# A change to a kernel

A Trainium2 kernel in Tile. Each change is traced through the code before it is run; then its result is given, and at the end why.

## The inputs

From the reference program:

~~~python
D_MODEL = 1024
BATCH = 1
SEQ = 512
DEPTH = 2
N_MIXERS = 2
N_A = (DEPTH + 1) // 2
N_B = DEPTH // 2
A_HEADS = 16
A_QK_DIM = 64
A_V_DIM = 64
A_KV_RANK = 256
IDX_HEADS = 8
IDX_DIM = 64
TOPK_MAX = 256
A_SPLITS = [A_HEADS * A_QK_DIM,
            A_HEADS * A_QK_DIM + A_KV_RANK,
            A_HEADS * A_QK_DIM + A_KV_RANK + IDX_HEADS * IDX_DIM,
            A_HEADS * A_QK_DIM + A_KV_RANK + IDX_HEADS * IDX_DIM + IDX_DIM]
A_IN = A_SPLITS[-1] + IDX_HEADS
B_HEADS = 8
B_HEAD_DIM = 64
B_QK = 2 * B_HEADS * B_HEAD_DIM
B_IN = 3 * B_QK
REL_BUCKETS = 32
REL_MAX_DIST = 128
BIAS_HEADS = A_HEADS
D_FF = 4 * D_MODEL
Q_BLOCK = 128
LN_EPS = 1e-5
NEG = -1e30
DN_ALPHA = (2 * DEPTH) ** 0.25
DN_BETA = (8 * DEPTH) ** -0.25
kernel_name = "hybrid_dsa_diffattn_deepnorm_adaln"
_drawn_inputs = setup_inputs
def setup_inputs(seed: int = 0) -> dict:
    key = jax.random.key(seed)
    ks = jax.random.split(key, 20)
    nrm = lambda k, shape, s: jax.random.normal(k, shape, jnp.float32) * s
    D = D_MODEL
    b_w_in = nrm(ks[10], (N_B, D, B_IN), D ** -0.5)
    b_w_in = b_w_in.at[..., 2 * B_QK:].multiply(DN_BETA)
    return {
        'x': nrm(ks[0], (BATCH, SEQ, D), 1.0),
        'c': nrm(ks[1], (BATCH, D), 1.0),
        'rel_bias': nrm(ks[2], (REL_BUCKETS, BIAS_HEADS), 0.5),
        'ada_w': nrm(ks[3], (DEPTH, D, 6 * D), 0.1 * D ** -0.5),
        'ada_b': nrm(ks[4], (DEPTH, 6 * D), 0.01),
        'ln_g': 1.0 + nrm(ks[5], (DEPTH, 2, D), 0.02),
        'ln_b': nrm(ks[6], (DEPTH, 2, D), 0.02),
        'a_w_in': nrm(ks[7], (N_A, D, A_IN), D ** -0.5),
        'a_kv_norm': 1.0 + nrm(ks[8], (N_A, A_KV_RANK), 0.02),
        'a_w_uk': nrm(ks[9], (N_A, A_HEADS, A_QK_DIM, A_KV_RANK), A_KV_RANK ** -0.5),
        'a_w_uv': nrm(ks[11], (N_A, A_HEADS, A_KV_RANK, A_V_DIM), DN_BETA * A_KV_RANK ** -0.5),
        'a_w_o': nrm(ks[12], (N_A, A_HEADS * A_V_DIM, D), DN_BETA * (A_HEADS * A_V_DIM) ** -0.5),
        'b_w_in': b_w_in,
        'b_lambda': nrm(ks[13], (N_B, 4, B_HEAD_DIM), 0.1),
        'b_subln': 1.0 + nrm(ks[14], (N_B, 2 * B_HEAD_DIM), 0.02),
        'b_w_o': nrm(ks[15], (N_B, B_QK, D), DN_BETA * B_QK ** -0.5),
        'mlp_w1': nrm(ks[16], (DEPTH, D, D_FF), D ** -0.5),
        'mlp_w2': nrm(ks[17], (DEPTH, D_FF, D), DN_BETA * D_FF ** -0.5),
    }
def setup_inputs(seed=0):
    import zlib
    import numpy as np
    out = dict(_drawn_inputs(seed))
    spreads = {}
    factors = {'ada_b': 3.547, 'a_kv_norm': 8.0, 'b_lambda': 8.0, 'b_subln': 8.0}
    for name, (base, spread) in spreads.items():
        noise = np.random.default_rng([zlib.crc32(name.encode()), seed]).standard_normal(out[name].shape)
        drawn = base * np.exp(spread * noise) if base else spread * noise
        out[name] = __import__('jax').numpy.asarray(drawn.astype(out[name].dtype))
    for name, factor in factors.items():
        out[name] = (out[name] * factor).astype(out[name].dtype)
    return out
~~~

## The kernel

This version passes the check below. Parts that the changes do not touch are left out, as marked.

~~~python
import math
from contextlib import ExitStack
import numpy as np
import concourse.bass as bass
import concourse.tile as tile
from concourse import mybir
from concourse.masks import make_identity
from concourse._compat import with_exitstack
F32 = mybir.dt.float32
F32R = mybir.dt.float32r
AF = mybir.ActivationFunctionType
ALU = mybir.AluOpType
PSUM = bass.MemoryType.PSUM
DRAM = bass.MemoryType.DRAM
P = 128
S = 512
D = 1024
DC = D // P
NT = S // P
DFF = 4096
HEADS = 16
HD = 64
# ... lines 23 to 25 left out
EPS = 1e-5
# ... lines 27 to 29 left out
ALPHA = 4 ** 0.25
# ... lines 31 to 52 left out
def hybrid_kernel(
# ... lines 54 to 56 left out
    a_w_in, a_kv_norm, a_w_uk, a_w_uv, a_w_o,
    b_w_in, b_lambda, b_subln, b_w_o, mlp_w1, mlp_w2,
    c_oh, c_causal, c_sel,
    out,
):
# ... lines 62 to 64 left out
    cp = ctx.enter_context(tc.tile_pool(name="const", bufs=1))
    wp = ctx.enter_context(tc.tile_pool(name="weights", bufs=6))
    hp = ctx.enter_context(tc.tile_pool(name="acts", bufs=1))
    pg = ctx.enter_context(tc.tile_pool(name="pages", bufs=1))
    tp = ctx.enter_context(tc.tile_pool(name="temps", bufs=2))
    ps = ctx.enter_context(tc.tile_pool(name="psum", bufs=1, space=PSUM))
    dr = ctx.enter_context(tc.tile_pool(name="scratch", bufs=1, space=DRAM))
    uid = [0]
    def nm(s):
        uid[0] += 1
        return f"{s}_{uid[0]}"
    GB = {"pg": 26, "rq": 8, "vo": 8}
    def page(dt=F32, tag="pg"):
        return pg.tile([P, 512], dt, tag=tag, name=nm(tag), bufs=GB[tag])
    TB = {"neg": 2, "ex": 5, "pt": 3, "bm": 3, "hk": 3}
    def temp(tag, dt=F32):
        return tp.tile([P, 512], dt, tag=tag, name=nm(tag), bufs=TB[tag])
    def small(shape, tag, bufs=4):
        return tp.tile(shape, F32, tag=tag, name=nm(tag), bufs=bufs)
    PB = {"d": 2, "l": 2, "t": 2, "o": 2}
    def bank(tag):
        return ps.tile([P, 512], F32, tag=tag, name=nm("ps" + tag), bufs=PB[tag])
    cyc = [0]
    def wide_bank():
        tag = ("d", "d", "l", "l", "o", "o")[cyc[0] % 6]
        cyc[0] += 1
        return bank(tag)
    def f(ap):
        return ap.bitcast(F32)
    def raw(shape, src, bufs=3):
        n = shape[0] * shape[1]
        t = wp.tile([P, 1024], F32, tag="raw", name=nm("raw"), bufs=bufs)
        v = t[:, :n].rearrange("p (a b) -> p a b", a=shape[0])
        nc.sync.dma_start(v, src)
        return v
    def split_sb(src, H, L, eng):
        nc.scalar.copy(H, src)
        eng.tensor_tensor(out=L, in0=src, in1=f(H), op=ALU.subtract)
    turn = [0]
    def wpiece(shape, src, eng=None):
        if eng is None:
            turn[0] += 1
            eng = nc.gpsimd if turn[0] % 2 else nc.vector
        n = shape[0] * shape[1]
        r = raw(shape, src)
        H = wp.tile([P, 1024], F32R, tag="wh", name=nm("wh"))
        L = wp.tile([P, 1024], F32R, tag="wl", name=nm("wl"))
        Hv = H[:, :n].rearrange("p (a b) -> p a b", a=shape[0])
        Lv = L[:, :n].rearrange("p (a b) -> p a b", a=shape[0])
        nc.scalar.copy(Hv, r)
        cuts = ((0, shape[0]),)
        if eng is nc.gpsimd and shape[0] > 1:
            cuts = ((0, shape[0] // 2), (shape[0] // 2, shape[0]))
        for a, b in cuts:
            eng.tensor_tensor(out=Lv[:, a:b], in0=r[:, a:b], in1=f(Hv[:, a:b]), op=ALU.subtract)
        return Hv, Lv
# ... lines 121 to 124 left out
    ident = cp.tile([P, P], F32, name="ident")
# ... lines 126 to 128 left out
    mhalf = cp.tile([P, 1], F32, name="mhalf")
# ... lines 130 to 152 left out
    subl = cp.tile([P, 1], F32, name="subl")
# ... lines 154 to 163 left out
    sil = cp.tile([P, 8], F32, name="sil")
    sig = cp.tile([P, 8], F32, name="sig")
    nc.scalar.activation(sig, c_col, AF.Exp, scale=-1.0)
# ... lines 167 to 169 left out
    silrep = cp.tile([P, 8, 32], F32, name="silrep")
    nc.vector.tensor_copy(silrep, sil.unsqueeze(2).to_broadcast([P, 8, 32]))
    modc = cp.tile([P, 2, 6, 8], F32, name="modc")
    def abcv(l, v):
        return abc[:, 48 * l + 8 * v : 48 * l + 8 * v + 8]
    hT = None
    def new_hT():
        H = hp.tile([P, 8, 512], F32R, tag="hth", name=nm("hth"))
        L = hp.tile([P, 8, 512], F32R, tag="htl", name=nm("htl"))
        return H, L
# ... lines 180 to 195 left out
    def input_mod(kc):
# ... lines 197 to 199 left out
        for part in range(2):
            src = srcs[part]
# ... lines 202 to 215 left out
    def input_chunk(kc):
        tb = bank("t")
# ... lines 218 to 276 left out
    nc.vector.tensor_tensor(out=lpr.rearrange("o (a d) -> o a d", a=2), in0=lv[:, :, 0, :], in1=lv[:, :, 1, :],
                            op=ALU.mult)
    lsum = small([1, 4], "lsum", 1)
    nc.vector.tensor_reduce(out=lsum[:, 0:2], in_=lpr.rearrange("o (a d) -> o a d", a=2), axis=mybir.AxisListType.X,
                            op=ALU.add)
    nc.scalar.activation(lsum[:, 0:2], lsum[:, 0:2], AF.Exp)
    nc.vector.tensor_tensor(out=lsum[:, 2:3], in0=lsum[:, 1:2], in1=lsum[:, 0:1], op=ALU.subtract)
    nc.vector.tensor_scalar(out=lsum[:, 3:4], in0=lsum[:, 2:3], scalar1=-LAM_INIT, scalar2=None, op0=ALU.add)
    lps = bank("t")
    nc.tensor.matmul(lps[:, 0:1], ones[0:1, :], lsum[:, 3:4], start=True, stop=True)
    neglam = cp.tile([P, 1], F32, name="neglam")
    nc.vector.tensor_copy(neglam, lps[:, 0:1])
    def denseT(o, w, act, toks=((0, 512),), nk=DC, wsl=slice(0, P)):
        for t0, t1 in toks:
# ... lines 291 to 302 stand in the diff
        else:
            nc.scalar.activation(t[a], o[a], AF.Copy, scale=scale)
# ... lines 305 to 315 stand in the diff
    def rstd_of(var, scale, tag):
        r = small([P, 1], tag)
# ... lines 318 to 361 stand in the diff
                yield
        o = bank("t")
        for j in range(4):
            nc.tensor.matmul(o[32 * j : 32 * j + 32, :], ones[:, 0:32], acc[j], start=True, stop=True,
# ... lines 366 to 375 stand in the diff
                nc.tensor.matmul(o[:, P * m : P * (m + 1)], g1[:, 4 * h + m : 4 * h + m + 1].to_broadcast([P, P]), ident,
# ... lines 377 to 389 stand in the diff
            nc.vector.bn_stats(out=st[:, h, :], in_=R[h])
# ... lines 391 to 400 stand in the diff
            res.append(pr)
        return res
    def next_coeffs(l, s, ml, vsh, vsc):
        A = small([P, 8], "nxa", 2)
        B = small([P, 8], "nxb", 2)
        nc.vector.scalar_tensor_tensor(out=A, in0=modc[:, ml, vsc, :], scalar=1.0, in1=lng(l, s), op0=ALU.add, op1=ALU.mult)
        nc.vector.scalar_tensor_tensor(out=B, in0=modc[:, ml, vsc, :], scalar=1.0, in1=lnb(l, s), op0=ALU.add, op1=ALU.mult)
        nc.vector.tensor_tensor(out=B, in0=B, in1=modc[:, ml, vsh, :], op=ALU.add)
        return A, B
    def to_hT(R, i, A, B, hT):
        for h in range(2):
            tb = bank("t")
            for m in range(4):
                nc.tensor.transpose(tb[:, P * m : P * (m + 1)], R[h][:, P * m : P * (m + 1)], ident)
            v = temp("bm")
            for m in range(4):
                k = 4 * h + m
                nc.scalar.activation(v[:, P * m : P * (m + 1)], tb[:, P * m : P * (m + 1)], AF.Identity,
                                     scale=A[:, k : k + 1], bias=B[:, k : k + 1])
            vv = v.rearrange("p (m t) -> p m t", m=4)
            split_sb(vv, hT[0][:, 4 * h : 4 * h + 4, P * i : P * (i + 1)], hT[1][:, 4 * h : 4 * h + 4, P * i : P * (i + 1)],
                     nc.vector)
    def finish(R, i, ln, coef, hT):
        mv, r = ln_stats(R)
        if coef is None:
            for h in range(2):
                nc.vector.scalar_tensor_tensor(out=R[h], in0=R[h], scalar=mv[:, 0:1], in1=ln[0][h], op0=ALU.subtract,
                                               op1=ALU.mult)
                nc.vector.scalar_tensor_tensor(out=R[h], in0=R[h], scalar=r, in1=ln[1][h], op0=ALU.mult, op1=ALU.add)
                nc.sync.dma_start(out[P * i : P * (i + 1), 512 * h : 512 * (h + 1)], R[h])
            return
        for h in range(2):
            nc.vector.tensor_scalar(out=R[h], in0=R[h], scalar1=mv[:, 0:1], scalar2=r, op0=ALU.subtract, op1=ALU.mult)
        to_hT(R, i, coef[0], coef[1], hT)
# ... lines 435 to 444 stand in the diff
            return [wpiece((2, 512), w[:, 2 * q : 2 * q + 2, 512 * h : 512 * (h + 1)], engs[h]) for q in range(nk // 2)]
        def step(pcs, o, i, k):
            a = act(k)
            al = (a[0][:, P * i : P * (i + 1)], a[1][:, P * i : P * (i + 1)])
            wr = (pcs[k // 2][0][:, k % 2, :], pcs[k // 2][1][:, k % 2, :])
            nc.tensor.matmul(o, al[1], wr[0], start=(k == 0), stop=False)
            nc.tensor.matmul(o, al[0], wr[1], start=False, stop=False)
            nc.tensor.matmul(o, al[0], wr[0], start=False, stop=(k == nk - 1))
        pcs = pieces(0)
        os = [bank(t) if t else wide_bank() for t in tags]
        for k in range(nk):
            for i, o in zip(lead, os):
# ... lines 457 to 471 stand in the diff
            for k in range(nk):
# ... lines 473 to 492 stand in the diff
        hks = {}
        def prepare(p):
            hk = temp("hk")
            base = tbd[0:1, 0:1]
            nc.sync.dma_start(hk.rearrange("q (h g) -> q h g", h=2),
                              bass.AP(tensor=base.tensor, offset=base.offset + 2 * p * 384,
                                      ap=[[1, P], [384, 2], [1, 256]]))
            hks[p] = hk
            qk[p] = {}
            yield from make(p, qk[p])
        def score(it):
            p, i, m = it
            q, (kh, kl) = qk[p][m]
            W = P * (i + 1)
            h = 2 * p + m
            lp = bank("l")
            nc.tensor.matmul(lp[:, 0:W], q[:, P * i : P * (i + 1)], kl[:, 0:W], start=True, stop=False)
            nc.tensor.matmul(lp[:, 0:W], q[:, P * i : P * (i + 1)], kh[:, 0:W], start=False, stop=True)
            neg = temp("neg")
            mx = small([P, 2], "mx")
            hk = hks[p]
# ... lines 514 to 525 left out
            if mask is not None and i > 0:
                bm = temp("bm")
# ... lines 528 to 534 left out
            e = temp("ex")
            nc.scalar.activation(e[:, 0:W], neg[:, 0:W], AF.Exp, bias=mx[:, 0:1], scale=-1.0, accum_out=sums[:, m : m + 1])
            return e
        def transposed(e, i, on_act):
            W = P * (i + 1)
            tb = bank("t")
            for j in range(i + 1):
                nc.tensor.transpose(tb[:, P * j : P * (j + 1)], e[:, P * j : P * (j + 1)], ident)
            t = temp("pt")
            if on_act:
                nc.scalar.copy(t[:, 0:W], tb[:, 0:W])
            else:
                nc.vector.tensor_copy(t[:, 0:W], tb[:, 0:W])
            return t
        es = {}
        for p in pairs[:depth]:
            for _ in prepare(p):
# ... lines 552 to 578 stand in the diff
                            op0=ALU.mult)
    iw_ps = bank("t")
    for i in range(1, NT):
        nc.tensor.transpose(iw_ps[:, 8 * i : 8 * i + 8], iwT[64:72, P * i : P * (i + 1)], ident[64:72, 64:72])
    iw = cp.tile([P, 32], F32, name="iw")
    nc.vector.tensor_copy(iw[:, 8:32], iw_ps[:, 8:32])
    iq = [qstack(iq_ps[h // 2], h % 2, 1.0, "rq") for h in range(IDXH)]
    ck_ps = []
    wck = [wpiece((4, RANK), w_in_v[:, 4 * q : 4 * q + 4, 1024:1280], nc.gpsimd) for q in range(2)]
    for i in range(NT):
        if i % 2 == 0:
            ckb = bank("d")
        o = ckb[:, 256 * (i % 2) : 256 * (i % 2) + 256]
        for k in range(DC):
# ... lines 593 to 596 left out
            nc.tensor.matmul(o, al[0], wr[0], start=False, stop=(k == DC - 1))
        ck_ps.append(o)
    work = {}
    for i in range(1, NT):
        W = P * (i + 1)
# ... lines 602 to 608 stand in the diff
            r = temp("neg")
            nc.scalar.activation(r[:, 0:W], lp[:, 0:W], AF.Relu)
            s = iw[:, 8 * i + h : 8 * i + h + 1]
            if h == 0:
                nc.vector.tensor_scalar(out=acc[:, 0:W], in0=r[:, 0:W], scalar1=s, scalar2=None, op0=ALU.mult)
            else:
                nc.vector.scalar_tensor_tensor(out=acc[:, 0:W], in0=r[:, 0:W], scalar=s, in1=acc[:, 0:W],
                                               op0=ALU.mult, op1=ALU.add)
        nc.vector.tensor_tensor(out=acc[:, P * i : W], in0=acc[:, P * i : W], in1=causal, op=ALU.add)
    ckH = [page(F32R) for _ in range(2)]
    ckL = [page(F32R) for _ in range(2)]
    ct_ps = [bank("t"), bank("t")]
    for i in range(NT):
        cs = temp("ex")
        ss = small([P, 1], "ckss")
        nc.scalar.activation(cs[:, 256:512], ck_ps[i], AF.Square, accum_out=ss)
        r = rstd_of(ss, 1.0 / RANK, "ckr")
        nc.vector.tensor_scalar(out=cs[:, 0:256], in0=ck_ps[i], scalar1=r, scalar2=None, op0=ALU.mult)
        for q in range(2):
            nc.tensor.transpose(ct_ps[q][:, P * i : P * (i + 1)], cs[:, P * q : P * (q + 1)], ident)
    for q in range(2):
        v = temp("bm")
        nc.vector.tensor_scalar(out=v, in0=ct_ps[q], scalar1=kvn[:, q : q + 1], scalar2=None, op0=ALU.mult)
# ... lines 632 to 641 stand in the diff
                wr = (wuv[q][0][:, 512 * h : 512 * (h + 1)], wuv[q][1][:, 512 * h : 512 * (h + 1)])
# ... lines 643 to 663 stand in the diff
            for _ in range(TOPK // 8):
                m8 = small([P, 8], "m8")
                nc.vector.max(out=m8, in_=w[:, 0:W])
                nc.vector.match_replace(out=w[:, 0:W], in_to_replace=m8, in_values=w[:, 0:W], imm_value=TAKEN)
            nc.vector.tensor_scalar(out=w[:, 0:W], in0=w[:, 0:W], scalar1=-2e38, scalar2=NEG, op0=ALU.is_gt, op1=ALU.mult)
    a_state = {}
    oA = {}
    def make_a(p, dst):
        uk = tp.tile([P, RANK], F32, tag="uk", name=nm("uk"))
        nc.sync.dma_start(uk, a_w_uk[0, 2 * p : 2 * p + 2].rearrange("h d r -> (h d) r"))
        wq = wpiece((8, P), w_in_v[:, :, P * p : P * (p + 1)], nc.gpsimd)
        o = bank("d")
        for k in range(DC):
# ... lines 677 to 683 stand in the diff
        uH = tp.tile([P, RANK], F32R, tag="uh", name=nm("uh"))
        uL = tp.tile([P, RANK], F32R, tag="ul", name=nm("ul"))
        split_sb(tb[:, 0:RANK], uH, uL, nc.vector)
        yield
        o = bank("d")
# ... lines 689 to 696 stand in the diff
        r = small([P, 1], "rs")
        nc.vector.reciprocal(r, sums[:, m : m + 1])
        nc.vector.tensor_scalar(out=e[:, 0:W], in0=e[:, 0:W], scalar1=r, scalar2=None, op0=ALU.mult)
        t = transposed(e, i, True)
        a_state[p, i, m] = t
        if i == 0 and m == 0:
            a_state["o", p] = bank("o")
        if m == 1:
            o = a_state["o", p]
            for j in range(i + 1):
                for mm in range(2):
                    h = 2 * p + mm
# ... lines 709 to 755 stand in the diff
                r = temp("neg")
                nc.scalar.activation(r, o, AF.Relu)
                a = temp("ex")
                nc.vector.scalar_tensor_tensor(out=a, in0=o, scalar=0.0, in1=r, op0=ALU.max, op1=ALU.mult)
# ... lines 760 to 765 stand in the diff
                c0 = 1024 * q + P * n
                w = wpiece((8, P), w1[:, :, c0 : c0 + P])
                o = wide_bank()
                if q == 0 and n < 4:
                    ws.append(w)
                    os.append(o)
                    denseT(o, w, hT, ((0, 256),))
                    if n == 3:
                        for m in range(4):
                            denseT(os[m], ws[m], hT, ((256, 512),))
                            act(os[m])
                else:
# ... lines 778 to 789 stand in the diff
                    finish(R[i], i, ln, coef, nT)
            wo = out_proj(w2[:, 8 * q : 8 * q + 8, :], lambda k: aT[k], 8, (0, 1, 2, 3), (None,) * 4,
                          (None, nc.vector if q == 3 else None))
# ... lines 793 to 803 stand in the diff
                n += 1
                if n % 6:
                    yield
    hT = mlp(0, mT, (0, 1), lambda: next_coeffs(0, 1, 1, 0, 1), next_mod())
    wb = b_w_in[0].rearrange("(k p) n -> p k n", p=P)
    V = [[None] * 4 for _ in range(NT)]
    pcs = [wpiece((2, 512), wb[:, 2 * q : 2 * q + 2, 2048:2560], nc.gpsimd) for q in range(4)]
    for i in range(NT):
        o = wide_bank()
        for k in range(DC):
# ... lines 814 to 817 left out
            nc.tensor.matmul(o, al[0], wr[0], start=False, stop=(k == DC - 1))
        t = page()
        nc.scalar.copy(t, o)
        V[i][0], V[i][1] = t[:, 0:256], t[:, 256:512]
    vpg = {}
    def make_v(g):
        w = [wpiece((4, 256), wb[:, 4 * q : 4 * q + 4, 2048 + 256 * g : 2048 + 256 * (g + 1)], nc.gpsimd) for q in range(2)]
        for i in range(NT):
            if i % 2 == 0:
                ob = bank("d")
            if g % 2 == 0:
                vpg[i] = page()
            o = ob[:, 256 * (i % 2) : 256 * (i % 2) + 256]
            for k in range(DC):
                al = (hT[0][:, k, P * i : P * (i + 1)], hT[1][:, k, P * i : P * (i + 1)])
                wr = (w[k // 4][0][:, k % 4, :], w[k // 4][1][:, k % 4, :])
                nc.tensor.matmul(o, al[1], wr[0], start=(k == 0), stop=False)
                nc.tensor.matmul(o, al[0], wr[1], start=False, stop=False)
                nc.tensor.matmul(o, al[0], wr[0], start=False, stop=(k == DC - 1))
# ... lines 837 to 843 stand in the diff
        wk = wpiece((8, P), wb[:, :, D + P * p : D + P * (p + 1)], nc.gpsimd)
        qo = bank("d")
        for k in range(DC):
            mm3(qo, (wq[0][:, k, :], wq[1][:, k, :]), (hT[0][:, k, :], hT[1][:, k, :]), k == 0, k == DC - 1)
            if k % 2:
                yield
        q = [qstack(qo, m, HD ** -0.5) for m in range(2)]
        ko = bank("d")
        for k in range(DC):
            mm3(ko, (wk[0][:, k, :], wk[1][:, k, :]), (hT[0][:, k, :], hT[1][:, k, :]), k == 0, k == DC - 1)
            if k % 2 and k < DC - 1:
                yield
        for m in range(2):
            dst[m] = (q[m], kstack(ko, m))
        if 0 < p < 5:
            if p % 2:
                vgen[0] = make_v(2 + p // 2)
            for _ in range(2):
# ... lines 862 to 864 left out
    def pv_b(p, i, m, es, sums, transposed):
        if m == 0:
            return
        W = P * (i + 1)
# ... lines 869 to 872 left out
        nc.vector.scalar_tensor_tensor(out=s, in0=sums[:, 0:1], scalar=neglam, in1=r[:, 1:2], op0=ALU.mult, op1=ALU.mult)
        nc.vector.scalar_tensor_tensor(out=e0[:, 0:W], in0=e1[:, 0:W], scalar=s, in1=e0[:, 0:W], op0=ALU.mult, op1=ALU.add)
        t = transposed(e0, i, i % 2 == 0)
        if i == 0:
            b_state["o", p] = bank("o")
            b_state["s", p] = small([P, 4], "bsum")
        nc.vector.tensor_copy(b_state["s", p][:, i : i + 1], sums[:, 0:1])
        o = b_state["o", p][:, P * i : P * (i + 1)]
        for j in range(i + 1):
# ... lines 882 to 913 stand in the diff
_CONSTS = {'bucket_onehot': _bucket_onehot, 'causal_tile': _causal_tile, 'row_picker': _row_picker}
_OUTS = [((1, S, D), 'float32')]
def kernel(**inputs):
# ... lines 917 to 919 left out
    from concourse import mybir as _mybir
    from concourse.bass_utils import run_bass_kernel_spmd as _run
    nc = _bacc.Bacc("TRN2", target_bir_lowering=False, num_devices=1, dynamic_dma_scratch_size=1024)
    arrays, args = {}, []
    for name in _INS + list(_CONSTS):
        a = _np.ascontiguousarray(inputs[name]) if name in inputs else _CONSTS[name]()
        arrays[f"in_{name}_dram"] = a
        args.append(nc.dram_tensor(f"in_{name}_dram", a.shape, _mybir.dt.from_np(a.dtype), kind="ExternalInput").ap())
    for i, (shape, dtype) in enumerate(_OUTS):
        dt = _mybir.dt.from_np(_np.dtype(dtype))
        args.append(nc.dram_tensor(f"out_{i}_dram", shape, dt, kind="ExternalOutput").ap())
# ... lines 931 to 935 left out
~~~

## The check

Each version is built for the chip and then run in the instruction-level simulator with its race detector on. The run must end, and the outputs must be finite and agree with the reference within bounds. A version can fail by a data race, a semaphore race, a deadlock, NaN or inf, wrong values, a read of memory that it has not written, or a refusal by the build. The simulator fills memory that was never written with NaN and refuses most reads of bytes that still belong to an earlier tile. Tile gives a tile its slot at its first write; tiles of one tag take their slots in the order in which the code first writes them, while other ready work may be reordered; a deadlock over slots is found when the kernel is built.

## Change 1, to the kernel above

~~~diff
--- before.py
+++ after.py
@@ -291,12 +291,12 @@
             for k in range(nk):
                 mm3(o[:, t0:t1], (w[0][:, k, wsl], w[1][:, k, wsl]), (act[0][:, k, t0:t1], act[1][:, k, t0:t1]),
                     k == 0, k == nk - 1)
-    def qstack(o, par, scale, tag="pg", eng=None):
+    def qstack(o, par, scale, tag="pg", sb=None):
         t = page(F32R, tag)
         a, b = slice(64 * par, 64 * par + 64), slice(64 - 64 * par, 128 - 64 * par)
-        if eng is not None:
-            nc.scalar.copy(t[a], o[a])
-            eng.tensor_tensor(out=t[b], in0=o[a], in1=f(t[a]), op=ALU.subtract)
+        if sb is not None:
+            nc.scalar.copy(t[a], sb[a])
+            nc.gpsimd.tensor_tensor(out=t[b], in0=sb[a], in1=f(t[a]), op=ALU.subtract)
         elif scale == 1.0:
             nc.scalar.copy(t[a], o[a])
             nc.vector.tensor_tensor(out=t[b], in0=o[a], in1=f(t[a]), op=ALU.subtract)
@@ -305,11 +305,15 @@
             nc.vector.scalar_tensor_tensor(out=t[b], in0=o[a], scalar=scale, in1=f(t[a]), op0=ALU.mult,
                                            op1=ALU.subtract)
         return t
-    def kstack(o, par):
+    def kstack(o, par, sb=None):
         kh, kl = page(F32R), page(F32R)
         a, b = slice(64 * par, 64 * par + 64), slice(64 - 64 * par, 128 - 64 * par)
-        nc.scalar.copy(kh[a], o[a])
-        nc.vector.tensor_tensor(out=kl[a], in0=o[a], in1=f(kh[a]), op=ALU.subtract)
+        if sb is not None:
+            nc.scalar.copy(kh[a], sb[a])
+            nc.gpsimd.tensor_tensor(out=kl[a], in0=sb[a], in1=f(kh[a]), op=ALU.subtract)
+        else:
+            nc.scalar.copy(kh[a], o[a])
+            nc.vector.tensor_tensor(out=kl[a], in0=o[a], in1=f(kh[a]), op=ALU.subtract)
         nc.sync.dma_start(f(kh[b]), f(kh[a]))
         nc.sync.dma_start(f(kl[b]), f(kl[a]))
         return kh, kl
@@ -318,44 +322,53 @@
         nc.gpsimd.tensor_scalar(out=r, in0=var, scalar1=scale, scalar2=EPS, op0=ALU.mult, op1=ALU.add)
         nc.gpsimd.tensor_tensor(out=r, in0=r, in1=mhalf, op=ALU.pow)
         return r
-    def ada_pe(l, va, vb):
+    def ada_pe(l, va, vb=None):
         res = []
         o = []
-        def step(k):
-            if k == 0:
+        n = DC if vb is not None else DC // 2
+        def step(s):
+            if s == 0:
                 o.append(bank("o"))
-            src = []
             for j in range(4):
-                t = page(tag="rq")
-                c0 = D * (va, va, vb, vb)[j] + 512 * (j % 2)
+                if vb is not None:
+                    k, c0 = s, D * (va, vb)[j // 2] + 512 * (j % 2)
+                else:
+                    k, c0 = 2 * s + j % 2, D * va + 512 * (j // 2)
+                t = page(tag="vo")
                 nc.sync.dma_start(t, ada_w[l, P * k : P * (k + 1), c0 : c0 + 512])
-                src.append(t)
-            for j in range(4):
-                nc.tensor.matmul(o[0][32 * j : 32 * j + 32, :], silrep[:, k, :], src[j],
-                                 start=(k == 0), stop=(k == DC - 1), tile_position=(0, 32 * j))
-            if k == DC - 1:
-                res.append(page(tag="rq"))
+                nc.tensor.matmul(o[0][32 * j : 32 * j + 32, :], silrep[:, k, :], t,
+                                 start=(s == 0), stop=(s == n - 1), tile_position=(0, 32 * j))
+            if s == n - 1:
+                res.append(page(tag="vo"))
                 nc.vector.tensor_copy(res[0], o[0])
-        return step, res
+        for s in range(n):
+            step(s)
+        ada_cols(l, va, vb, res[0])
     def ada_cols(l, va, vb, res):
         o = bank("t")
         ov = o.rearrange("p (m r) -> p m r", m=4)
         for m in range(4):
             nc.tensor.transpose(ov[:, m, :], res[:, P * m : P * (m + 1)], ident)
         for j in range(4):
-            v = (va, va, vb, vb)[j]
-            c = slice(4 * (j % 2), 4 * (j % 2) + 4)
-            nc.vector.tensor_tensor(out=modc[:, l, v, c], in0=ov[:, :, 32 * j : 32 * j + 1].rearrange("p m o -> p (m o)"),
-                                    in1=abcv(l, v)[:, c], op=ALU.add)
+            col = ov[:, :, 32 * j : 32 * j + 1].rearrange("p m o -> p (m o)")
+            if vb is not None:
+                v, h, partial = (va, vb)[j // 2], j % 2, False
+            else:
+                v, h, partial = va, j // 2, j % 2 == 1
+            c = slice(4 * h, 4 * h + 4)
+            nc.vector.tensor_tensor(out=modc[:, l, v, c], in0=col, in1=modc[:, l, v, c] if partial else abcv(l, v)[:, c],
+                                    op=ALU.add)
     def ada_dve(l, va, vb, tag):
+        vs = (va,) if vb is None else (va, vb)
         acc = [page(tag=tag) for _ in range(4)]
         for k in range(DC):
-            for n, v in enumerate((va, vb)):
+            for n, v in enumerate(vs):
                 r = raw((1, 1024), adaw[l][:, k : k + 1, D * v : D * (v + 1)])
                 for h in range(2):
-                    src, a = r[:, 0, 512 * h : 512 * (h + 1)], acc[2 * n + h]
-                    if k == 0:
-                        nc.vector.tensor_scalar(out=a, in0=src, scalar1=sil[:, 0:1], scalar2=None, op0=ALU.mult)
+                    src = r[:, 0, 512 * h : 512 * (h + 1)]
+                    a = acc[2 * n + h] if vb is not None else acc[2 * h + k % 2]
+                    if k == 0 or (vb is None and k == 1):
+                        nc.vector.tensor_scalar(out=a, in0=src, scalar1=sil[:, k : k + 1], scalar2=None, op0=ALU.mult)
                     else:
                         nc.vector.scalar_tensor_tensor(out=a, in0=src, scalar=sil[:, k : k + 1], in1=a,
                                                        op0=ALU.mult, op1=ALU.add)
@@ -366,10 +379,10 @@
                              tile_position=(0, 32 * j))
         nc.vector.tensor_copy(acc[0], o)
         ada_cols(l, va, vb, acc[0])
-    def gain(l, v):
+    def gain(l, v, tag="pg"):
         g1 = small([P, 8], "g1", 2)
         nc.vector.tensor_scalar(out=g1, in0=modc[:, l, v, :], scalar1=1.0, scalar2=None, op0=ALU.add)
-        g = [page(tag="vo"), page(tag="vo")]
+        g = [temp(tag) if tag in TB else page(tag=tag) for _ in range(2)]
         for h in range(2):
             o = bank("t")
             for m in range(4):
@@ -377,13 +390,10 @@
                                  start=True, stop=True)
             nc.scalar.copy(g[h], o)
         return g
-    def add_scaled(R, h, o, g, first, eng):
+    def add_scaled(R, h, o, g, eng):
         t = temp("pt")
         nc.vector.tensor_tensor(out=t, in0=o, in1=g[h], op=ALU.mult)
-        if first:
-            nc.vector.scalar_tensor_tensor(out=R[h], in0=R[h], scalar=ALPHA, in1=t, op0=ALU.mult, op1=ALU.add)
-        else:
-            eng.tensor_tensor(out=R[h], in0=R[h], in1=t, op=ALU.add)
+        eng.tensor_tensor(out=R[h], in0=R[h], in1=t, op=ALU.add)
     def ln_stats(R):
         st = small([P, 2, 6], "bnst")
         for h in range(2):
@@ -391,10 +401,10 @@
         mv = small([P, 2], "bnmv")
         nc.vector.bn_aggr(out=mv, in_=st)
         return mv, rstd_of(mv[:, 1:2], 1.0, "lnr")
-    def ln_pages(l, s):
+    def ln_pages(l, s, tag):
         res = []
         for src in (ln_g, ln_b):
-            pr = [page(tag="vo"), page(tag="vo")]
+            pr = [page(tag=tag), page(tag=tag)]
             for h in range(2):
                 nc.sync.dma_start(pr[h], src[l, s : s + 1, 512 * h : 512 * (h + 1)].partition_broadcast(P)
                                   .rearrange("q o n -> q (o n)"))
@@ -435,10 +445,15 @@
         later.append((R, ln))
     later = []
     def affine_later():
-        for R, ln in later:
+        ln = ln_pages(*later[0][1], "pg")
+        for pr in ln:
+            for t in pr:
+                nc.scalar.activation(t, t, AF.Copy, scale=ALPHA)
+        for R, _ in later:
             for h in range(2):
                 nc.gpsimd.tensor_tensor(out=R[h], in0=R[h], in1=ln[0][h], op=ALU.mult)
                 nc.gpsimd.tensor_tensor(out=R[h], in0=R[h], in1=ln[1][h], op=ALU.add)
+                yield
         later.clear()
     def out_proj(w, act, nk, lead, tags, engs):
         def pieces(h):
@@ -457,15 +472,15 @@
                 step(pcs, o, i, k)
             if k < nk - 1:
                 yield
-        R, g, first, fin = yield
+        R, g, fin = yield
         for i, o in zip(lead, os):
-            add_scaled(R[i], 0, o, g, first, nc.gpsimd)
+            add_scaled(R[i], 0, o, g, nc.gpsimd)
         for i in range(NT):
             if i not in lead:
                 o = wide_bank()
                 for k in range(nk):
                     step(pcs, o, i, k)
-                add_scaled(R[i], 0, o, g, first, nc.gpsimd)
+                add_scaled(R[i], 0, o, g, nc.gpsimd)
         pcs = pieces(1)
         if fin is None:
             os = [wide_bank() for i in range(NT)]
@@ -473,20 +488,20 @@
                 for i in range(NT):
                     step(pcs, os[i], i, k)
             for i in range(NT):
-                add_scaled(R[i], 1, os[i], g, first, nc.gpsimd)
+                add_scaled(R[i], 1, os[i], g, nc.gpsimd)
         else:
             for i in range(NT):
                 o = wide_bank()
                 for k in range(nk):
                     step(pcs, o, i, k)
-                add_scaled(R[i], 1, o, g, first, nc.vector)
+                add_scaled(R[i], 1, o, g, nc.vector)
                 if i > 0:
                     fin(i - 1)
             fin(NT - 1)
         yield
-    def run_out(gen, R, g, first, fin):
-        gen.send((R, g, first, fin))
-    def attend(pairs, make, mask, pv, done, after, LA, early=None, depth=1):
+    def run_out(gen, R, g, fin):
+        gen.send((R, g, fin))
+    def attend(pairs, make, mask, pv, done, out, LA, early=None, depth=1):
         items = [(p, i, m) for p in pairs for i in range(NT) for m in range(2)]
         st = {}
         qk = {}
@@ -552,27 +567,39 @@
                 pass
         if early is not None:
             early()
-        ahead = None
+        ahead = iter(())
+        weights, first, tile_done = out
+        last = pairs[-1]
         for n in range(len(items) + LA):
             if n < len(items):
                 p, i, m = items[n]
                 if (i, m) == (0, 0):
-                    if p + depth <= pairs[-1] + 1:
-                        for _ in ahead or ():
-                            pass
-                        ahead = prepare(p + depth) if p + depth in pairs else after()
+                    for _ in ahead:
+                        pass
+                    if p + depth in pairs:
+                        ahead = prepare(p + depth)
+                    elif p == last:
+                        ahead = first()
                 es[items[n]] = score(items[n])
                 next(ahead, None)
+                if p >= last - 1:
+                    next(weights, None)
             if n >= LA:
                 p, i, m = items[n - LA]
                 pv(p, i, m, es, st[p, i], transposed)
                 if m == 1:
                     es.pop((p, i, 0)), es.pop((p, i, 1)), st.pop((p, i))
-                    if i == NT - 1:
-                        done(p)
+                    if p == last:
+                        if i == 0:
+                            for _ in weights:
+                                pass
+                            for _ in ahead:
+                                pass
+                        done(p, i)
+                        tile_done(i)
+                    elif i == NT - 1:
+                        done(p, None)
                         qk.pop(p)
-        for _ in ahead:
-            pass
     ik = kstack(ik_ps, 0)
     iwT = page()
     nc.vector.tensor_scalar(out=iwT[64:72, :], in0=ik_ps[64:72, :], scalar1=IDXH ** -0.5 * HD ** -0.5, scalar2=None,
@@ -602,7 +629,7 @@
         acc = page()
         work[i] = acc
         for h in range(IDXH):
-            lp = bank("l")
+            lp = bank("lo"[h // 2 % 2])
             qs = iq[h][:, P * i : P * (i + 1)]
             nc.tensor.matmul(lp[:, 0:W], qs, ik[1][:, 0:W], start=True, stop=False)
             nc.tensor.matmul(lp[:, 0:W], qs, ik[0][:, 0:W], start=False, stop=True)
@@ -632,10 +659,9 @@
         split_sb(v, ckH[q], ckL[q], nc.vector)
     wuv = [wpiece((HEADS, HD), a_w_uv[0][:, P * q : P * (q + 1), :].rearrange("h p d -> p h d"), nc.gpsimd) for q in range(2)]
     wuv = [tuple(t.rearrange("p h d -> p (h d)") for t in w) for w in wuv]
-    V = []
-    for i in range(NT):
-        row = []
-        for h in range(2):
+    V = [[None, None] for _ in range(NT)]
+    for h in range(2):
+        for i in range(NT):
             o = bank("d")
             for q in range(2):
                 al = (ckH[q][:, P * i : P * (i + 1)], ckL[q][:, P * i : P * (i + 1)])
@@ -643,21 +669,11 @@
                 nc.tensor.matmul(o, al[1], wr[0], start=(q == 0), stop=False)
                 nc.tensor.matmul(o, al[0], wr[1], start=False, stop=False)
                 nc.tensor.matmul(o, al[0], wr[0], start=False, stop=(q == 1))
-            t = page(tag="vo")
-            nc.scalar.copy(t, o)
-            row.append(t)
-        V.append(row)
-    ada1, res1 = ada_pe(0, 2, 3)
-    ada2, res2 = ada_pe(0, 4, 5)
-    def late_mod():
-        for k in range(DC):
-            ada1(k)
-        ada_cols(0, 2, 3, res1[0])
-        for k in range(DC):
-            ada2(k)
-        ada_cols(0, 4, 5, res2[0])
+            V[i][h] = page(tag="rq")
+            nc.scalar.copy(V[i][h], o)
     def topk():
-        late_mod()
+        ada_pe(0, 3, 4)
+        ada_pe(0, 2)
         for i in range(1, NT):
             W = P * (i + 1)
             w = work[i]
@@ -677,7 +693,11 @@
             mm3(o, (wq[0][:, k, :], wq[1][:, k, :]), (hT[0][:, k, :], hT[1][:, k, :]), k == 0, k == DC - 1)
             if k % 2:
                 yield
-        q = [qstack(o, m, HD ** -0.5) for m in range(2)]
+        sb = None
+        if p < 3:
+            sb = temp("bm")
+            nc.scalar.activation(sb, o, AF.Copy, scale=HD ** -0.5)
+        q = [qstack(o, m, HD ** -0.5, sb=sb) for m in range(2)]
         tb = bank("t")
         for c in range(2):
             nc.tensor.transpose(tb[:, P * c : P * (c + 1)], uk[:, P * c : P * (c + 1)], ident)
@@ -689,8 +709,11 @@
         for c in range(2):
             mm3(o, (uH[:, P * c : P * (c + 1)], uL[:, P * c : P * (c + 1)]), (ckH[c], ckL[c]), c == 0, c == 1)
             yield
+        if p < 3:
+            sb = temp("bm")
+            nc.scalar.copy(sb, o)
         for m in range(2):
-            dst[m] = (q[m], kstack(o, m))
+            dst[m] = (q[m], kstack(o, m, sb))
     def pv_a(p, i, m, es, sums, transposed):
         W = P * (i + 1)
         e = es[p, i, m]
@@ -709,47 +732,81 @@
                     nc.tensor.matmul(o[64 * mm : 64 * mm + 64, P * i : P * (i + 1)],
                                      V[j][h // 8][:, 64 * (h % 8) : 64 * (h % 8) + 64],
                                      a_state[p, i, mm][:, P * j : P * (j + 1)], start=(j == 0), stop=(j == i))
-    def done_a(p):
-        oA[p] = page(tag="rq")
-        nc.scalar.copy(oA[p], a_state["o", p])
-    def after_mixer(w, src, oT, parts):
-        def gen():
-            oT.extend(new_hT())
-            wo = out_proj(w.rearrange("(k p) n -> p k n", p=P), lambda k: (oT[0][:, k, :], oT[1][:, k, :]), 8,
-                          (0, 1, 2), ("d", "d", "o"), (nc.gpsimd, nc.vector))
-            parts.append(wo)
-            for p in range(8):
+    def done_a(p, i):
+        if p not in oA:
+            oA[p] = page(F32R, "vo")
+        c = slice(0, S) if i is None else slice(P * i, P * (i + 1))
+        nc.scalar.copy(f(oA[p][:, c]), a_state["o", p][:, c])
+    def mixer_out(w, src, R, ln_idx, prepare, mT):
+        W, oT, acc, gc = [], [], {}, []
+        def weights():
+            for k in range(8):
+                row = w[P * k : P * (k + 1)]
+                if k < 6:
+                    p = wpiece((2, 512), row.rearrange("p (a n) -> p a n", a=2), nc.gpsimd)
+                    H, L = [p[0][:, h, :] for h in range(2)], [p[1][:, h, :] for h in range(2)]
+                else:
+                    r = raw((1, 1024), row.rearrange("p (a n) -> p a n", a=1))
+                    H, L = [page(F32R) for _ in range(2)], [page(F32R) for _ in range(2)]
+                    for h in range(2):
+                        split_sb(r[:, 0, 512 * h : 512 * (h + 1)], H[h], L[h], nc.gpsimd)
+                W.append((H, L))
+                yield
+        def step(i, h, k):
+            o = acc[i, h]
+            a = [t[:, P * i : P * (i + 1)] for t in oT[k]]
+            nc.tensor.matmul(o, a[1], W[k][0][h], start=(k == 0), stop=False)
+            nc.tensor.matmul(o, a[0], W[k][1][h], start=False, stop=False)
+            nc.tensor.matmul(o, a[0], W[k][0][h], start=False, stop=(k == 7))
+        def first():
+            gc.extend(prepare())
+            acc[0, 0], acc[0, 1] = bank("d"), bank("d")
+            for p in range(7):
                 while p not in src:
                     yield
-                split_sb(src[p], oT[0][:, p, :], oT[1][:, p, :], nc.gpsimd if p % 2 else nc.vector)
-                next(wo)
+                L = src[p]
+                H = page(F32R)
+                split = nc.gpsimd if p % 2 else nc.vector
+                nc.scalar.copy(H, f(L))
+                split.tensor_tensor(out=L, in0=f(L), in1=f(H), op=ALU.subtract)
+                oT.append((H, L))
+                for h in range(2):
+                    step(0, h, p)
                 yield
-        return gen
-    oT, parts = [], []
-    attend(range(8), make_a, work, pv_a, done_a, after_mixer(a_w_o[0], oA, oT, parts), 3, topk, 2)
-    gt0 = gain(0, 2)
-    R = []
-    for i in range(NT):
-        row = []
-        for h in range(2):
-            t = page(tag="rq")
-            nc.sync.dma_start(t, x[P * i : P * (i + 1), 512 * h : 512 * (h + 1)])
-            row.append(t)
-        R.append(row)
-    ln = ln_pages(0, 0)
-    coef = next_coeffs(0, 0, 0, 3, 4)
+        def tile_done(i):
+            if i == 0:
+                oT.append((page(F32R), src[7]))
+                mT.extend(new_hT())
+            c = slice(P * i, P * (i + 1))
+            H, L = [t[:, c] for t in oT[7]]
+            nc.scalar.copy(H, f(L))
+            nc.vector.tensor_tensor(out=L, in0=f(L), in1=f(H), op=ALU.subtract)
+            if i > 0:
+                for h in range(2):
+                    acc[i, h] = bank("d")
+                for k in range(7):
+                    for h in range(2):
+                        step(i, h, k)
+            for h in range(2):
+                step(i, h, 7)
+                add_scaled(R[i], h, acc[i, h], gc[0], nc.vector if i == 3 else nc.gpsimd)
+            finish(R[i], i, ln_idx, gc[1], mT)
+        return weights(), first, tile_done
+    R = [[None, None] for _ in range(NT)]
     mT = []
-    def w_o_fin(ln, coef, mT):
-        def fin(i):
-            if not mT:
-                mT.extend(new_hT())
-            finish(R[i], i, ln, coef, mT)
-        return fin
-    run_out(parts[0], R, gt0, True, w_o_fin(ln, coef, mT))
+    def before_out_a():
+        for i in range(NT):
+            for h in range(2):
+                R[i][h] = page(tag="rq")
+                nc.sync.dma_start(R[i][h], x[P * i : P * (i + 1), 512 * h : 512 * (h + 1)])
+                nc.scalar.activation(R[i][h], R[i][h], AF.Copy, scale=ALPHA)
+        return gain(0, 2, "hk"), next_coeffs(0, 0, 0, 3, 4)
+    attend(range(8), make_a, work, pv_a, done_a, mixer_out(a_w_o[0], oA, R, (0, 0), before_out_a, mT), 3, topk, 2)
     def mlp(l, hT, ln_idx, coef_fn, side):
         w1 = mlp_w1[l].rearrange("(k p) n -> p k n", p=P)
         w2 = mlp_w2[l].rearrange("(k p) n -> p k n", p=P)
         nT = []
+        aff = affine_later()
         for q in range(4):
             aT = []
             def act(o):
@@ -760,6 +817,7 @@
                 H, L = page(F32R), page(F32R)
                 split_sb(a, H, L, nc.vector)
                 aT.append((H, L))
+                next(aff, None)
                 next(side, None)
             ws, os = [], []
             for n in range(8):
@@ -778,12 +836,15 @@
                     denseT(o, w, hT)
                     act(o)
             if q == 0:
-                affine_later()
-                gc = gain(l, 5)
+                for _ in aff:
+                    pass
+                for _ in range(8 if l == 0 else 0):
+                    next(side, None)
+                gc = gain(l, 5, "vo")
             fin = None
             if q == 3:
-                ln = ln_pages(*ln_idx)
                 coef = coef_fn() if coef_fn else None
+                ln = ln_idx if coef else ln_pages(*ln_idx, "vo")
                 def fin(i):
                     if coef is not None and not nT:
                         nT.extend(new_hT())
@@ -793,11 +854,10 @@
             for k in range(8):
                 next(wo)
                 next(side, None)
-            run_out(wo, R, gc, q == 0, fin)
+            run_out(wo, R, gc, fin)
         return nT
     def next_mod():
-        for _ in range(8):
-            yield
+        yield from ada_dve(0, 5, None, "vo")
         n = 0
         for va, vb in ((0, 1), (3, 4), (2, 5)):
             for _ in ada_dve(1, va, vb, "vo"):
@@ -837,7 +897,8 @@
             V[i][g] = vpg[i][:, 256 * (g % 2) : 256 * (g % 2) + 256]
             nc.scalar.copy(V[i][g], o)
             yield
-    affine_later()
+    for _ in affine_later():
+        pass
     vgen = [None]
     def make_b(p, dst):
         wq = wpiece((8, P), wb[:, :, P * p : P * (p + 1)], nc.gpsimd)
@@ -882,32 +943,34 @@
             nc.tensor.matmul(o, t[:, P * j : P * (j + 1)], V[j][p // 2][:, P * (p % 2) : P * (p % 2 + 1)],
                              start=(j == 0), stop=(j == i))
     oB = {}
-    def done_b(p):
+    def done_b(p, t):
         ob, s0 = b_state["o", p], b_state["s", p]
+        tiles = range(NT) if t is None else (t,)
+        ts = slice(tiles[0], tiles[-1] + 1)
+        cs = slice(P * tiles[0], P * (tiles[-1] + 1))
         on = temp("bm")
         ss = small([P, 4], "bss")
-        for i in range(NT):
+        for i in tiles:
             c = slice(P * i, P * (i + 1))
             nc.scalar.activation(on[:, c], ob[:, c], AF.Square, accum_out=ss[:, i : i + 1])
         e2 = small([P, 4], "be2")
-        nc.vector.scalar_tensor_tensor(out=e2, in0=s0, scalar=P * EPS, in1=s0, op0=ALU.mult, op1=ALU.mult)
-        nc.vector.tensor_tensor(out=ss, in0=ss, in1=e2, op=ALU.add)
-        nc.vector.tensor_scalar(out=ss, in0=ss, scalar1=1.0 / P, scalar2=None, op0=ALU.mult)
-        nc.gpsimd.tensor_tensor(out=ss, in0=ss, in1=mhalf.to_broadcast([P, 4]), op=ALU.pow)
-        for i in range(NT):
+        nc.vector.scalar_tensor_tensor(out=e2[:, ts], in0=s0[:, ts], scalar=P * EPS, in1=s0[:, ts], op0=ALU.mult, op1=ALU.mult)
+        nc.vector.tensor_tensor(out=ss[:, ts], in0=ss[:, ts], in1=e2[:, ts], op=ALU.add)
+        nc.vector.tensor_scalar(out=ss[:, ts], in0=ss[:, ts], scalar1=1.0 / P, scalar2=None, op0=ALU.mult)
+        nc.gpsimd.tensor_tensor(out=ss[:, ts], in0=ss[:, ts], in1=mhalf.to_broadcast([P, len(tiles)]), op=ALU.pow)
+        for i in tiles:
             c = slice(P * i, P * (i + 1))
             nc.vector.tensor_scalar(out=on[:, c], in0=ob[:, c], scalar1=ss[:, i : i + 1], scalar2=None, op0=ALU.mult)
-        for i in range(NT):
+        tb = ob if t is None else bank("t")
+        for i in tiles:
             c = slice(P * i, P * (i + 1))
-            nc.tensor.transpose(ob[:, c], on[:, c], ident)
-        oB[p] = page(tag="vo")
-        nc.scalar.activation(oB[p], ob, AF.Copy, scale=subl)
-    oT, parts = [], []
-    attend(range(8), make_b, None, pv_b, done_b, after_mixer(b_w_o[0], oB, oT, parts), 3)
-    ln = ln_pages(1, 0)
-    coef = next_coeffs(1, 0, 1, 3, 4)
+            nc.tensor.transpose(tb[:, c], on[:, c], ident)
+        if p not in oB:
+            oB[p] = page(F32R, "vo")
+        nc.scalar.activation(f(oB[p][:, cs]), tb[:, cs], AF.Copy, scale=subl)
     mT = []
-    run_out(parts[0], R, gain(1, 2), True, w_o_fin(ln, coef, mT))
+    attend(range(8), make_b, None, pv_b, done_b,
+           mixer_out(b_w_o[0], oB, R, (1, 0), lambda: (gain(1, 2, "hk"), next_coeffs(1, 0, 1, 3, 4)), mT), 3)
     mlp(1, mT, (1, 1), None, iter(()))
 _INS = ['x', 'c', 'rel_bias', 'ada_w', 'ada_b', 'ln_g', 'ln_b', 'a_w_in', 'a_kv_norm', 'a_w_uk', 'a_w_uv', 'a_w_o',
         'b_w_in', 'b_lambda', 'b_subln', 'b_w_o', 'mlp_w1', 'mlp_w2']
~~~

### Trace

**Step 1. Hunks in order.**
- `qstack`, `kstack`: optional SBUF source `sb`, subtract on GpSimd.
- `ada_pe`, `ada_cols`, `ada_dve`: single-vector mode; `ada_pe` runs at once on "vo" pages.
- `gain`: tag argument, "hk" temps possible. `add_scaled` loses `first` and ALPHA. `ln_pages` takes a tag.
- `affine_later`: a generator that loads the LN pages ("pg") and scales them by ALPHA.
- `out_proj`, `run_out`: drop `first`.
- `attend`: drives `weights`, `first`, `tile_done`; per-tile `done` for the last pair.
- Indexer banks alternate "l"/"o". Layer A `V` moves to "rq". `topk` calls `ada_pe(0,3,4)`, `ada_pe(0,2)`.
- `make_a`: `sb = temp("bm")` for p<3.
- `done_a`, `done_b`: pages become F32R "vo", written through `f()`.
- `mixer_out` replaces `after_mixer`; `before_out_a` loads x into "rq".
- `mlp`, `next_mod`: affine interleaved, `ada_dve(0,5,None)` added.

**Step 2. Is GpSimd given legal operands?** `sb` is an SBUF temp, so no PSUM operand reaches it. Both inputs are slice `a`. In `qstack` the output is `t[b]`: par=0 reads partitions 0-63 and writes 64-127. The Trainium skill, "GPSIMD Engine Reference", says each core works on its own 16 partitions for `tensor_tensor`. It does not say whether a shifted output is refused. The old `eng` branch had no printed caller, so it proves nothing. This is a possible refusal. The scale is applied once, in `AF.Copy, scale=HD ** -0.5`; for p≥3 `sb` stays None.

**Step 3. Single-vector modulation.** `ada_pe(0,2)`: n=4, column tile j takes k=2s+j%2, half j//2. Over s=0..3, j=0 sums k=0,2,4,6 and j=1 sums 1,3,5,7. `ada_cols` writes with bias at j=0,2 and adds `modc` at j=1,3. Each j owns its quadrant, so `start=(s == 0)` clears no other group. `ada_dve` uses `acc[2*h + k%2]`, initialised at k=0 and 1, the same layout. `ada_dve(0,5,None)` yields 8 times, and the ninth `next` runs `ada_cols`. At q=0, eight `act` calls plus eight more give 16, before `gain(0,5,"vo")` reads `modc[:,0,5]`.

**Step 4. ALPHA.** Four residual adds need it. x is scaled in `before_out_a`. The other three residuals pass through `affine_later`, where gain and bias are both scaled: in `mlp(0)`, before layer B, and in `mlp(1)`. `later[0][1]` is the tuple (0,0), (0,1), (1,0) in turn. `aff` is drained at q=0 before `run_out` adds to R. Each add carries one factor.

**Step 5. "rq" slots (8), layer A.** `iq` holds 8 and is released after the indexer. `V` then takes 8. `first()` starts at p=7, n=56, and `before_out_a` writes 8 more "rq" pages. These need `V` released. Pair 7 has h=14,15, so it reads only `V[j][1]`; `V[j][0]` is last read by pair 3, so four slots are free. R is written in the order R[0][0], R[0][1], R[1][0], R[1][1], which get those four. `V[j][1]` is read by tiles i≥j, and `V[0][1]` last at tile 3, so all four come free only at pv of (7,3,1). R[2] is first needed by `tile_done(2)`, which the code places before that pv.

**Step 6. Does that close a cycle?** pv (7,3,1) needs `t` tiles of tag "pt" (3 slots), written in code order. With LA=3: pv(7,2,1) at n=64, then `tile_done(2)`, pv(7,3,0) at n=65, pv(7,3,1) at n=66. `tile_done(2)` calls `add_scaled` twice, each taking a "pt" temp: A0, A1. Each is released only after `R[h] = R[h] + t`, which needs R[2][h].
- After n=64, the `t` tiles of (7,2,0), (7,2,1) are released by their matmuls. A0 and A1 hold two slots.
- `t`(7,3,0) takes the third slot. Its readers are the matmuls under `if m == 1`, which also read `a_state[p,i,1]`.
- `t`(7,3,1) needs a fourth slot. Can one come free? In the m==1 loop, `t`(7,3,0) is read for j=0..3 with mm=0, interleaved in code with the mm=1 matmuls. The two write different partition halves, 0-63 and 64-127, of one bank tile.

If the four mm=0 matmuls may be scheduled ahead, `t`(7,3,0) is released, `t`(7,3,1) gets its slot and the cycle opens. If matmuls into one bank keep code order, mm=0, j=1 follows mm=1, j=0, which waits for `t`(7,3,1).

**Step 7. Correction to step 5, and partial release.** Tile 2 reads j=0..2 and tile 3 reads j=0..3, so no `V[j][1]` is free earlier. Each `V[j][1]` is read by both mm=0 (columns 384-447) and mm=1 (448-511). Under code order the chain is: R[2][0] waits for a `V` slot, which needs mm=1 at j=0, which needs `t`(7,3,1), which needs a "pt" slot, held by A0, A1 (waiting on R[2]) and `t`(7,3,0) (waiting on j=1..3). That is a closed cycle. One further link: `finish(R[2])` takes "t" banks and "bm" temps, but pv's "t" banks follow those of `to_hT` for tile 2 in first-write order. `to_hT(R,2)` transposes R[2][h] into `bank("t")`, written in code before `transposed(e,3)` of (7,3,0) takes its `bank("t")`. Same tag, so the transposes for (7,3,0) are first written after those of R[2]. This link holds whatever the matmul order: pv(7,3,·) waits on R[2], and R[2] waits on pv(7,3,1). The cycle is certain, given that tag order.

**Step 8. An earlier link.** `scalar.activation(R, R, scale=ALPHA)` waits on the loads but is reorderable work and adds nothing. R[0] and R[1] proceed, so the stall begins at tile 2. `V` frees four slots only.

**Step 9. Other places.** "vo": `oA` holds 8 pages until tile 3, and `gain` moved to "hk" (3 slots: hk[7] plus two, after hk[6] ends). In layer B, `V` is on "pg" and R is reused, so no such cycle arises. "wh" has 6 slots for k<6, written after `make(7)`'s weights; k=6,7 go to "pg". `done_b(7,i)` transposes into a fresh "t" bank, since `ob` still accumulates. `f(oA[p][:, c])` is written as F32 into an F32R page; in `tile_done` the subtract rewrites `L` as F32R before the matmuls read it. Whether the builder objects, the Trainium skill does not say.

**Step 10. Forecast.** The slot cycle of steps 5 to 7 is certain from the printed lines: eight `V` pages fill "rq", four stay live until the last pv, R[2] needs one of them, and that pv stands behind R[2] in tag "t". The possible refusals of steps 2 and 9 could come earlier during tracing but are unproven. The build is expected to report a deadlock.

Verdict before the run: it deadlocks (chance of passing: 12 in 100).

### Result

The version deadlocked.

~~~text
DeadlockException: Deadlock detected!
Tile rq_960_3219 (needed by I-3220, InstDMACopy from kernel.py::801) is waiting for a slot of tag 'rq' of pool 'pages' (bufs=8); all of that tag's slots are held by rq_214_1056, rq_216_1065, rq_218_1074, rq_220_1083, rq_956_3207, rq_957_3210, rq_958_3213, rq_959_3216.
Tile hk_1679_7064 (needed by I-7065, InstDMACopy from kernel.py::512) is waiting for a slot of tag 'hk' of pool 'temps' (bufs=3); all of that tag's slots are held by hk_1659_6971, hk_965_3233, hk_966_3234.
Tile psd_1101_3865 (needed by I-3866, InstMatmult from kernel.py::122) is waiting for a slot of tag 'd' of pool 'psum' (bufs=2); all of that tag's slots are held by psd_1087_3768, psd_1088_3769.
Tile wh_1161_4245 (needed by I-4247, InstTensorCopy from kernel.py::114) is waiting for a slot of tag 'wh' of pool 'weights' (bufs=6); all of that tag's slots are held by wh_1099_3860, wh_1103_3892, wh_1107_3923, wh_1111_3955, wh_1143_4154, wh_1152_4200.
Tile raw_1186_4361 (needed by I-4362, InstDMACopy from kernel.py::98) is waiting for a slot of tag 'raw' of pool 'weights' (bufs=3); all of that tag's slots are held by raw_1160_4243, raw_1169_4289, raw_1185_4357.
Tile vo_1183_4352 (needed by I-4360, InstTensorScalarPtr from kernel.py::371) is waiting for a slot of tag 'vo' of pool 'pages' (bufs=8); all of that tag's slots are held by vo_1018_3420, vo_1122_4030, vo_1123_4031, vo_1124_4032, vo_1125_4033, vo_1180_4349, vo_1181_4350, vo_1182_4351.
If the tiles on a line above must be live at the same time, raise bufs= for their tag or give some of them another tag.
  line 994, in kernel: with _tile.TileContext(nc, schedule_with_timeline_sim=True) as tc:
~~~

## Trying a fix

Steps 5 to 7 found this. `rq_960` is `R[2][0]`; its tag's eight slots hold the four `V[j][1]` (`rq_214` to `rq_220`) and `R[0]`, `R[1]` (`rq_956` to `rq_959`). Tile 2's residual needs slots available before the last pv, without growing the pool.

~~~diff
--- before.py
+++ after.py
@@ -445,4 +445,5 @@
         later.append((R, ln))
     later = []
+    staged = []
     def affine_later():
         ln = ln_pages(*later[0][1], "pg")
@@ -450,10 +451,13 @@
             for t in pr:
                 nc.scalar.activation(t, t, AF.Copy, scale=ALPHA)
-        for R, _ in later:
+        for n, (R, _) in enumerate(later):
             for h in range(2):
-                nc.gpsimd.tensor_tensor(out=R[h], in0=R[h], in1=ln[0][h], op=ALU.mult)
-                nc.gpsimd.tensor_tensor(out=R[h], in0=R[h], in1=ln[1][h], op=ALU.add)
+                t = page(tag="rq") if n in staged else R[h]
+                nc.gpsimd.tensor_tensor(out=t, in0=R[h], in1=ln[0][h], op=ALU.mult)
+                nc.gpsimd.tensor_tensor(out=t, in0=t, in1=ln[1][h], op=ALU.add)
+                R[h] = t
                 yield
         later.clear()
+        staged.clear()
     def out_proj(w, act, nk, lead, tags, engs):
         def pieces(h):
@@ -779,4 +783,7 @@
                 mT.extend(new_hT())
             c = slice(P * i, P * (i + 1))
+            if R[i][0] is None:
+                load_x(i, "pg")
+                staged.append(i)
             H, L = [t[:, c] for t in oT[7]]
             nc.scalar.copy(H, f(L))
@@ -795,10 +802,12 @@
     R = [[None, None] for _ in range(NT)]
     mT = []
+    def load_x(i, tag):
+        for h in range(2):
+            R[i][h] = page(tag=tag)
+            nc.sync.dma_start(R[i][h], x[P * i : P * (i + 1), 512 * h : 512 * (h + 1)])
+            nc.scalar.activation(R[i][h], R[i][h], AF.Copy, scale=ALPHA)
     def before_out_a():
-        for i in range(NT):
-            for h in range(2):
-                R[i][h] = page(tag="rq")
-                nc.sync.dma_start(R[i][h], x[P * i : P * (i + 1), 512 * h : 512 * (h + 1)])
-                nc.scalar.activation(R[i][h], R[i][h], AF.Copy, scale=ALPHA)
+        for i in range(2):
+            load_x(i, "rq")
         return gain(0, 2, "hk"), next_coeffs(0, 0, 0, 3, 4)
     attend(range(8), make_a, work, pv_a, done_a, mixer_out(a_w_o[0], oA, R, (0, 0), before_out_a, mT), 3, topk, 2)
~~~

At tile 2, "pg" holds at most 8 weight, 8 H, 6 query/key and 1 or 2 work pages, so `R[2]` fits in 26; the finished scores make room for `R[3]`. `affine_later` moves both to "rq" once `V` is dead; `mlp(0)` then peaks at 16 + 4 + 4 "pg" pages. Layer B needs exactly 26 at its tail, since `R` has left "pg". Risks: that tight count, and faults in layer B or values that the deadlock hid. Chance of passing: 73 in 100.

The patched version was refused by the build.

~~~text
DOES NOT COMPILE: [INTERNAL_ERROR] [NCC_INLA001] Unhandled exception with message: === BIR verification failed ===
Reason: Instruction output is consumed by FP32r matmult I-3245 but is not rounded to FP32r
Instruction: I-1848
Opcode: TensorCopy
Instruction Source: (TensorCopy: I-1848)Source Kernel "kernel:"File "kernel.py",line 743
Output index: 0
Argument AP:
Access Pattern: [[512,128],[1,512]]
Offset: 0
Memory Location: {vo_465_1847}@SB<0,165024>(128x2048)#Internal DebugInfo: <vo_465_1847||[128, 512]>
[cut]
~~~

### A second try, on top of the first

The slot deadlock is gone: the build passed scheduling, and a fault it hid now shows, the one step 9 left open. The message, cut at its end, names `vo_465_1847`, written by TensorCopy I-1848 and read by FP32r matmult I-3245. That is `oA[p]`: `done_a` writes it through `f()`, as plain F32, and `mixer_out` later subtracts into the same page and feeds it to `step`. The verifier judges every writer of that page, so the later rounded subtract does not excuse the first copy. `done_b` makes the same slip. Rounding that copy would lose the low half, so the value needs an F32 tile apart from L. Pairs 0 to 6 can rotate through "vo", each source released once split. Pair 7's source must be a short-lived per-tile "bm" temp, or "vo" would need a ninth slot.

~~~diff
--- before.py
+++ after.py
@@ -738,8 +738,7 @@
                                      a_state[p, i, mm][:, P * j : P * (j + 1)], start=(j == 0), stop=(j == i))
     def done_a(p, i):
-        if p not in oA:
-            oA[p] = page(F32R, "vo")
+        oA[p] = page(tag="vo") if i is None else temp("bm")
         c = slice(0, S) if i is None else slice(P * i, P * (i + 1))
-        nc.scalar.copy(f(oA[p][:, c]), a_state["o", p][:, c])
+        nc.scalar.copy(oA[p][:, c], a_state["o", p][:, c])
     def mixer_out(w, src, R, ln_idx, prepare, mT):
         W, oT, acc, gc = [], [], {}, []
@@ -769,9 +768,9 @@
                 while p not in src:
                     yield
-                L = src[p]
-                H = page(F32R)
+                full = src[p]
+                H, L = page(F32R), page(F32R, "vo")
                 split = nc.gpsimd if p % 2 else nc.vector
-                nc.scalar.copy(H, f(L))
-                split.tensor_tensor(out=L, in0=f(L), in1=f(H), op=ALU.subtract)
+                nc.scalar.copy(H, full)
+                split.tensor_tensor(out=L, in0=full, in1=f(H), op=ALU.subtract)
                 oT.append((H, L))
                 for h in range(2):
@@ -780,5 +779,5 @@
         def tile_done(i):
             if i == 0:
-                oT.append((page(F32R), src[7]))
+                oT.append((page(F32R), page(F32R, "vo")))
                 mT.extend(new_hT())
             c = slice(P * i, P * (i + 1))
@@ -787,6 +786,7 @@
                 staged.append(i)
             H, L = [t[:, c] for t in oT[7]]
-            nc.scalar.copy(H, f(L))
-            nc.vector.tensor_tensor(out=L, in0=f(L), in1=f(H), op=ALU.subtract)
+            full = src[7][:, c]
+            nc.scalar.copy(H, full)
+            nc.vector.tensor_tensor(out=L, in0=full, in1=f(H), op=ALU.subtract)
             if i > 0:
                 for h in range(2):
@@ -975,7 +975,6 @@
             c = slice(P * i, P * (i + 1))
             nc.tensor.transpose(tb[:, c], on[:, c], ident)
-        if p not in oB:
-            oB[p] = page(F32R, "vo")
-        nc.scalar.activation(f(oB[p][:, cs]), tb[:, cs], AF.Copy, scale=subl)
+        oB[p] = page(tag="vo") if t is None else temp("bm")
+        nc.scalar.activation(oB[p][:, cs], tb[:, cs], AF.Copy, scale=subl)
     mT = []
     attend(range(8), make_b, None, pv_b, done_b,
~~~

Every printed compute write to an F32R page now rounds, and each split reads an unrounded F32 tile. "vo" peaks at 8: seven sources plus one L, later eight L pages. Each "bm" source is freed by its tile's split, so the three slots turn over. Scheduling already passed once, though new tile order could still trip it. What remains is a further build rule, or a race or wrong value that only the simulator would show. Chance of passing: 80 in 100.

The patched version passed the check.

The run confirms that "rq" and "vo" now suffice and that F32 sources satisfy the build's verifier; it was not run on a chip. The first try's count of work pages rests on where the mask is read, in lines that are left out. The patch cures both faults, giving up the early load of `R[2]` and `R[3]` and the in-place split of the mixer's output. "seven sources plus one L" is wrong: three L pages are written before `oA[6]`, though 8 still bounds them. Nor "must" the last source be "bm": another tag with room would do.

## Why change 1 failed

The cycle follows from one rule: tiles of one tag are first written in code order, so work placed later in a tag cannot go ahead to free what earlier work needs. Here `tile_done(2)` stands before tile 3's `pv` in tag "t", yet needs the slots that this `pv` frees. The waits as coded cannot be met. The message shows the full "rq" tag and its holders; the link through "t" is read from the code. Before the change x was loaded after `attend` had ended, and `V` lay on "vo", so no page of `R` stood in the way.

The second fault is one of dtype. A copy or subtract into a page that an FP32r matmul reads has to write it rounded, and the build held the first, unrounded copy into `oA` against the page although a rounded subtract overwrote it later. Before the change `after_mixer` split `src[p]` into the separate `oT` tiles, so that page never fed an FP32r matmul.

On a chip. The build stops while the instructions are being ordered, so no program exists and nothing reaches a chip.

The trace in hindsight. Step 7 decided the first fault, on the count of step 5. Step 6's "pt" cycle hung on the unsettled order of matmuls into one bank; step 7's "t" link made it unnecessary. Step 4 took `later[0][1]` from `later.append((R, ln))` and the passed tuples. Step 9 named the second fault as a doubt: the build does object to the `f(oA[p][:, c])` write, but only after the slots are ordered, where step 10 thought such a refusal might come earlier. The patched version keeps step 2's shifted `t[b]` write and passed, so that doubt is settled for the check. It also keeps `tile_done` inside the loop, which shows that the per-tile pipeline passes the check once `R[2]` and `R[3]` no longer wait for the `V` slots and the split reads F32 tiles.

To carry over. When a tile is put on a full tag and its consumer moves into a pipelined loop, find the last reader of the slots it needs, and check whether that reader waits for the consumer, by data or because its tiles come after the consumer's in the code order of any shared tag, PSUM tags included. When a page is to be reused in place as an FP32r matmul operand, check the dtype of each write into it, not of the last one alone.
